# A change to a kernel

A Trainium2 kernel in Tile. Each change is traced through the code before it is run; then its result is given, and at the end why.

## The inputs

From the reference program:

~~~python
D_MODEL = 1024
BATCH = 1
SEQ = 256
DEPTH = 1
MEM_LEN = 256
NSA_HEADS = 8
NSA_GROUPS = 2
NSA_HPG = NSA_HEADS // NSA_GROUPS
NSA_DH = D_MODEL // 16
NSA_WIDTH = NSA_HEADS * NSA_DH
KV_WIDTH = NSA_GROUPS * NSA_DH
CMP_LEN = 32
CMP_STRIDE = 16
SEL_BLOCK = 64
SEL_TOP = 16
WINDOW = 512
NSA_QBLOCK = 64
CONV_WIDTH = D_MODEL // 2
CONV_K = 31
GLA_HEADS = 4
GLA_DK = D_MODEL // 16
GLA_DV = D_MODEL // 8
GLA_RANK = 16
GLA_TAU = 16.0
GLA_CHUNK = 64
REL_BUCKETS = 32
REL_MAX_DIST = 128
XA_HEADS = 4
XA_DH = D_MODEL // XA_HEADS
N_EXPERTS = 32
TOP_K = 4
D_EXPERT = D_MODEL
SWIGLU_ALPHA = 1.702
SWIGLU_LIMIT = 7.0
MOE_BLOCK = 128
N_BRANCH = 3
BRANCH_WIDTH = D_MODEL // 2
DEEPNORM_ALPHA = (2 * DEPTH) ** 0.25
DEEPNORM_BETA = (8 * DEPTH) ** -0.25
IN_SIZES = (NSA_WIDTH, 6 * KV_WIDTH, 3 * NSA_HEADS, 2 * CONV_WIDTH,
            GLA_HEADS * GLA_DK, GLA_HEADS * GLA_DK, GLA_HEADS * GLA_DV, GLA_RANK,
            GLA_HEADS * GLA_DV, N_BRANCH * D_MODEL)
~~~

The reference program's inputs, by name, type and shape:

~~~text
x: float32 [1, 256, 1024]
mem: float32 [1, 256, 1024]
rel_bias: float32 [32, 8]
w_in: float32 [1, 1024, 6952]
cmp_pe: float32 [1, 2, 32, 64]
cmp_w1: float32 [1, 2, 32, 64, 64]
cmp_b1: float32 [1, 2, 64]
cmp_w2: float32 [1, 2, 64, 64]
conv_w: float32 [1, 31, 512]
conv_b: float32 [1, 512]
conv_norm_g: float32 [1, 512]
conv_norm_b: float32 [1, 512]
gla_gate_w: float32 [1, 16, 256]
gla_gate_b: float32 [1, 256]
gla_norm_g: float32 [1, 128]
w_branch: float32 [1, 3, 512, 1024]
w_out: float32 [1, 1024, 1024]
xa_wq: float32 [1, 1024, 1024]
xa_wkv: float32 [1, 1024, 2048]
xa_wo: float32 [1, 1024, 1024]
router_w: float32 [1, 1024, 32]
router_b: float32 [1, 32]
expert_w_gu: float32 [1, 32, 1024, 2048]
expert_b_gu: float32 [1, 32, 2048]
expert_w_down: float32 [1, 32, 1024, 1024]
expert_b_down: float32 [1, 32, 1024]
norm_g: float32 [1, 3, 1024]
norm_b: float32 [1, 3, 1024]
~~~

## The kernel

This version passes the check below. Parts that the changes do not touch are left out, as marked.

~~~python
import math
from contextlib import ExitStack
import numpy as np
import concourse.bass as bass
import concourse.tile as tile
from concourse import mybir
import concourse._compat as _compat
def _warn_once_fixed(msg, *args, **kwargs):
    kwargs.pop("level", None)
_compat.warn_once_per_call_stack = _warn_once_fixed
_compat.log.warn_once_per_call_stack = _warn_once_fixed
try:
    bass.log.warn_once_per_call_stack = _warn_once_fixed
except Exception:
    pass
F32 = mybir.dt.float32
F32R = mybir.dt.float32r
I32 = mybir.dt.int32
U32 = mybir.dt.uint32
AF = mybir.ActivationFunctionType
ALU = mybir.AluOpType
AX = mybir.AxisListType
ENG = mybir.EngineType
PSUM = bass.MemoryType.PSUM
DRAM = bass.MemoryType.DRAM
P = 128
S = 256
D = 1024
E = 32
CAP = 64
ALPHA = 2.0 ** 0.25
NEG = -1.0e30
TAPS = 31
NCMP = 15
R0 = 6
RM = 12
class Front:
    def __init__(self, tc, I, dbg):
        self.tc, self.nc, self.I, self.dbg = tc, tc.nc, I, dbg
    def dump(self, name, ap):
        if self.dbg and name in self.dbg:
            self.nc.sync.dma_start(self.dbg[name], ap)
    def copy(self, out, in_, scale=1.0):
        self.nc.scalar.activation(out, in_, AF.Copy, scale=scale)
    def split(self, h, l, src):
        self.copy(h, src)
        self.nc.vector.tensor_sub(l, src, h.bitcast(F32))
    def transpose(self, out, in_):
        k = in_.shape[0]
        self.nc.tensor.transpose(out, in_, self.ident[0:k, 0:k])
    def bank(self):
        return self.ps_s.tile([P, 512], F32, name="s")
    def wslot(self, w, r0, c0, n, pair=False):
        t = self.ring.tile([P, 4, 512], F32, name="w")
        self.nc.sync.dma_start(t[:, :, :n], w[r0:r0 + 512, c0:c0 + n].rearrange("(j p) c -> p j c", p=P))
        h = self.wsp.tile([P, 4, 512], F32R, name="wh")
        l = self.wsp.tile([P, 4, 512], F32R, name="wl")
        if pair:
            for j in range(4):
                hv, lv = (a[:, j, :].rearrange("p (i g d) -> p i g d", i=4, g=2) for a in (h, l))
                self.split(hv, lv, t[:, j, :].rearrange("p (g i d) -> p i g d", g=2, i=4))
        else:
            self.split(h[:, :, :n], l[:, :, :n], t[:, :, :n])
        return h, l
    def project(self, w, c0, n, outs, x, nslots=2, pair=False):
        nc = self.nc
        xh, xl = x
        nb = 1 + max(o[0] for o in outs)
        banks = []
        for b in range(nb):
            bk = self.ps_b.tile([P, 512], F32, name="big")
            banks.append(bk)
        seen = set()
        for s in range(nslots):
            wh, wl = self.wslot(w, s * 512, c0, n, pair)
            for j in range(4):
                kt = s * 4 + j
                last = kt == nslots * 4 - 1
                for o in outs:
                    b, off = o[0], o[1]
                    if o[2] == 'T':
                        ops = ((o[3](wh, j), xh[:, kt, :]), (o[3](wh, j), xl[:, kt, :]), (o[3](wl, j), xh[:, kt, :]))
                        dst = banks[b][:, off:off + S]
                    else:
                        t = o[4]
                        ts = slice(t * P, t * P + P)
                        a, z = o[3]
                        ops = ((xh[:, kt, ts], wh[:, j, a:z]), (xh[:, kt, ts], wl[:, j, a:z]), (xl[:, kt, ts], wh[:, j, a:z]))
                        dst = banks[b][:, off:off + z - a]
                    for i, (l, r) in enumerate(ops):
                        nc.tensor.matmul(dst, l, r, start=(b not in seen), stop=(last and i == 2), skip_group_check=True)
                        seen.add(b)
        return banks
    @staticmethod
    def col(a):
        return lambda w, j: w[:, j, a:a + P]
    def projT(self, w, c0, x, nslots=2, pair=False):
        return self.project(w, c0, 512, [(m // 2, (m % 2) * S, 'T', self.col(m * P)) for m in range(4)], x, nslots, pair)
    def projN(self, w, c0, x, nslots=2):
        return self.project(w, c0, 512, [(t, 0, 'N', (0, 512), t) for t in range(2)], x, nslots)
    def to_T(self, pool, nat, nk, name, nbufs=None):
        h = pool.tile([P, nk, S], F32R, name=name + "h", bufs=nbufs)
        l = pool.tile([P, nk, S], F32R, name=name + "l", bufs=nbufs)
        for k2 in range(nk // 2):
            b = self.bank()
            for k in range(2):
                for t in range(2):
                    self.transpose(b[:, k * S + t * P:k * S + t * P + P],
                                   nat[:, t, (k2 * 2 + k) * P:(k2 * 2 + k) * P + P])
            v = b[:].rearrange("p (k t) -> p k t", k=2)
            self.split(h[:, 2 * k2:2 * k2 + 2, :], l[:, 2 * k2:2 * k2 + 2, :], v)
        return h, l
    def bcast_rows(self, dst, src):
        n = src.shape[-1]
        self.nc.scalar.dma_start(dst, bass.AP(tensor=src.tensor, offset=src.offset, ap=[[0, P], [1, n]]))
    def consts(self, cst):
        nc, I = self.nc, self.I
        self.ident = cst.tile([P, P], F32, name="ident")
        self.ones = cst.tile([P, P], F32, name="ones")
        nc.vector.memset(self.ones[:], 1.0)
        nc.gpsimd.affine_select(out=self.ident[:], in_=self.ones[:], pattern=[[-1, P]], compare_op=ALU.is_equal,
                                fill=0.0, base=0, channel_multiplier=1)
        self.nhalf = cst.tile([P, 8], F32, name="nhalf")
        nc.vector.memset(self.nhalf[:], -0.5)
    def rpow(self, pool, out, in_, eps, n):
        v = pool.tile([P, 8], F32, name="rp")
        self.nc.vector.tensor_scalar_add(v[:, :n], in_, eps)
        self.nc.gpsimd.tensor_tensor(out=out, in0=v[:, :n], in1=self.nhalf[:, :n], op=ALU.pow)
    def norm(self, pool, r, out, gb):
        nc = self.nc
        st = pool.tile([P, 2, 6], F32, name="st")
        for c in range(2):
            nc.vector.bn_stats(st[:, c, :], r[:, c * 512:c * 512 + 512])
        mv = pool.tile([P, 2], F32, name="mv")
        nc.vector.bn_aggr(mv[:], st[:])
        rs = pool.tile([P, 1], F32, name="rs")
        self.rpow(pool, rs[:], mv[:, 1:2], 1e-5, 1)
        nc.vector.tensor_scalar(out, r, mv[:, 0:1], rs[:, 0:1], op0=ALU.subtract, op1=ALU.mult)
        nc.vector.tensor_mul(out, out, gb[:, 0, :])
        nc.vector.tensor_add(out, out, gb[:, 1, :])
    def rel_table(self, pool):
        nc, I = self.nc, self.I
        rel = pool.tile([33, 8], F32, name="rel")
        nc.vector.memset(rel[:], NEG)
        nc.scalar.dma_start(rel[0:32, :], I['rel_bias'])
        oh = pool.tile([33, 512], F32, name="oh")
        nc.scalar.dma_start(oh[:], I['onehot'])
        q = pool.tile([P, 8, 512], F32, name="relq")
        for h in range(8):
            b = self.bank()
            nc.tensor.matmul(b[:], rel[:, h:h + 1].to_broadcast([33, P]), oh[:], start=True, stop=True)
            if h % 2:
                nc.vector.tensor_copy(q[:, h, :], b[:])
            else:
                self.copy(q[:, h, :], b[:])
        skew = self.dram.tile([P, 8, 512], F32, name="skew")
        nc.scalar.dma_start(skew[:], q[:])
        return skew
    def rel_wide(self, wide, skew):
        d = skew[:]
        self.nc.scalar.dma_start(wide[:], bass.AP(tensor=d.tensor, offset=d.offset + 127,
                                                  ap=[[8 * 512 - 1, P], [512, 8], [1, 384]]))
    def conv_in(self, pool):
        nc, I = self.nc, self.I
        w = I['w_in']
        rows = pool.tile([34, 512], F32, name="crow")
# ... lines 167 to 170 left out
        self.cp = cp = pool.tile([P, 4, 34], F32, name="cp")
# ... lines 172 to 175 left out
        u = pool.tile([P, 4, 30 + S], F32, name="cu")
        nc.vector.memset(u[:, :, 0:30], 0.0)
        sg = pool.tile([P, 4, S], F32, name="csg")
# ... lines 179 to 186 left out
    def conv_out(self, pool, opool):
        nc = self.nc
        u, cp = self.cu, self.cp
        y = pool.tile([P, 4, S], F32, name="cy")
# ... lines 191 to 195 left out
        omean = pool.tile([P, P], F32, name="omean")
# ... lines 197 to 201 left out
        sq = pool.tile([P, 4, S], F32, name="csg")
# ... lines 203 to 207 left out
        rs = pool.tile([P, 2], F32, name="crs")
# ... lines 209 to 215 left out
        sg = pool.tile([P, 4, S], F32, name="csg")
        nc.scalar.activation(sg[:], y[:], AF.Sigmoid)
        nc.vector.tensor_mul(y[:], y[:], sg[:])
        h = opool.tile([P, 4, S], F32R, name="boh")
        l = opool.tile([P, 4, S], F32R, name="bol")
        self.split(h[:], l[:], y[:])
        self.dump('conv', y[:])
        return h, l
    def gla_in(self, keep, pool):
        nc, I = self.nc, self.I
        w = I['w_in']
        self.gq = pool.tile([P, 2, S], F32, name="gq")
        self.gk = pool.tile([P, 2, S], F32, name="gk")
# ... lines 229 to 231 left out
        self.gv = pool.tile([P, 2, 512], F32, name="gv")
# ... lines 233 to 235 left out
        gg = pool.tile([P, P], F32, name="gg")
        self.bcast_rows(gg[:], I['gla_norm_g'])
        self.sgr = pool.tile([P, 2, 512], F32, name="sgr")
# ... lines 239 to 244 left out
    def misc_in(self, keep, pool):
        nc, I = self.nc, self.I
        w = I['w_in']
        mw = pool.tile([P, 8, 40], F32, name="mw")
        nc.scalar.dma_start(mw[:, :, 0:16], w[:, 3352:3368].rearrange("(j p) c -> p j c", p=P))
        nc.scalar.dma_start(mw[:, :, 16:40], w[:, 1280:1304].rearrange("(j p) c -> p j c", p=P))
        mh = pool.tile([P, 8, 40], F32R, name="mh")
        ml = pool.tile([P, 8, 40], F32R, name="ml")
# ... lines 253 to 262 left out
        ga = pool.tile([P, 2, 16], F32, name="ga")
        nc.vector.tensor_copy(ga[:], v[:, :, 0:16])
        self.ng = keep.tile([P, 2, 8, 3], F32, name="ng")
# ... lines 266 to 269 left out
        gaT = pool.tile([16, S], F32, name="gaT")
        nc.vector.tensor_copy(gaT[:], b[0:16, 0:S])
        gw = pool.tile([16, S], F32, name="gw")
# ... lines 273 to 276 left out
        z = pool.tile([P, 2, S], F32, name="gz")
        for m in range(2):
            nc.vector.tensor_scalar_add(z[:, m, :], b[:, m * S:m * S + S], self.rowc[:, m:m + 1])
        az = pool.tile([P, 2, S], F32, name="ge")
# ... lines 281 to 284 left out
        self.gB = pool.tile([P, 2, 2, P], F32, name="gB")
# ... lines 286 to 289 left out
    def gla(self, pool, opool):
        nc, I = self.nc, self.I
        lm = pool.tile([P, 6, P], I32, name="lm")
        nc.scalar.dma_start(lm[:], I['levels'])
        at = pool.tile([P, 2, 4, P], F32, name="gat")
        ax = pool.tile([P, 2, 2, P], F32, name="gax")
        nc.vector.memset(at[:], 0.0)
        B = self.gB[:].rearrange("p m t s -> p (m t s)")
        q = self.gq[:].rearrange("p m t -> p (m t)")
        k = self.gk[:].rearrange("p m t -> p (m t)")
        for lev in range(-1, 8):
            if lev < 0:
                L = R = None
            else:
# ... lines 304 to 306 left out
                dd = pool.tile([P, 512], F32, name="gd", bufs=2)
                xx = pool.tile([P, 512], F32, name="gx", bufs=3)
# ... lines 309 to 353 left out
        oc = pool.tile([P, 2, 512], F32, name="goc")
        for t in range(2):
# ... lines 356 to 362 left out
            ss = pool.tile([P, 4], F32, name="gss")
            junk = pool.tile([P, P], F32, name="junk")
# ... lines 365 to 367 left out
            rs = pool.tile([P, 4], F32, name="grs")
# ... lines 369 to 373 left out
        self.dump('gla', oc[:])
        return self.to_T(opool, oc, 4, "bo")
    def nsa_in(self, pool):
        nc, I = self.nc, self.I
        w = I['w_in']
        self.nq = pool.tile([P, 4, S], F32, name="nq")
# ... lines 380 to 382 left out
        pe = pool.tile([16, 2, P], F32, name="pe")
        for kv in range(2):
            nc.scalar.dma_start(pe[:, kv, :], I['cmp_pe'][kv].rearrange("(a b) d -> a (b d)", b=2))
        b = self.bank()
        for kv in range(2):
            self.transpose(b[:, kv * 16:kv * 16 + 16], pe[:, kv, :])
        peT = pool.tile([P, 2, 16], F32, name="peT")
        nc.vector.tensor_copy(peT[:], b[:, 0:32].rearrange("p (a l) -> p a l", a=2))
        b = self.project(w, 512, 512, [(0, 0, 'T', self.col(0)), (0, S, 'T', self.col(P)), (1, 0, 'T', self.col(2 * P)),
                                       (1, S, 'N', (384, 512), 0), (1, S + P, 'N', (384, 512), 1)], self.x)
        self.nk = pool.tile([P, 2, S], F32, name="nk")
        self.nv = pool.tile([P, 2, 2, P], F32, name="nv")
        blk = pool.tile([P, 2, 16, 2, NCMP], F32, name="blk")
        for kv in range(2):
            for g in range(2):
                for lp in range(2):
                    src = b[0][g * 64:g * 64 + 64, kv * S + lp:kv * S + lp + 1]
                    src = bass.AP(tensor=src.tensor, offset=src.offset, ap=[src.ap[0], [2, 16], [16, NCMP]])
                    rr = slice(lp * 64, lp * 64 + 64)
                    nc.vector.tensor_add(blk[rr, kv, :, g, :], src, peT[rr, kv, :, None].to_broadcast([64, 16, NCMP]))
        self.copy(self.nk[:, 0, :], b[1][:, 0:S])
        self.copy(self.nv[:, 0], b[1][:, S:].rearrange("p (t c) -> p t c", t=2))
# ... lines 405 to 407 left out
        w1 = self.ring.tile([P, 2, 16, 64], F32, name="w")
        for kv in range(2):
            nc.sync.dma_start(w1[:, kv], I['cmp_w1'][kv].rearrange("(a b) d e -> (b d) a e", b=2))
        w2 = pool.tile([P, 64], F32, name="cw2")
        nc.scalar.dma_start(w2[:], I['cmp_w2'].rearrange("k d e -> (k d) e"))
        b = self.bank()
        for kv in range(2):
            for a in range(16):
                nc.tensor.matmul(b[kv * 64:kv * 64 + 64, 0:30], w1[:, kv, a, :], blk[:, kv, a].rearrange("p g c -> p (g c)"),
                                 start=(a == 0), stop=(a == 15), skip_group_check=True)
        y = pool.tile([P, 30], F32, name="cmy")
        nc.vector.tensor_scalar_add(y[:], b[:, 0:30], self.rowc[:, 2:3])
        t2 = pool.tile([P, 30], F32, name="cmt")
# ... lines 421 to 433 left out
        self.kc = pool.tile([P, NCMP], F32, name="kc")
        nc.vector.tensor_copy(self.kc[:], b[:, 0:NCMP])
        self.vc = pool.tile([NCMP, P], F32, name="vc")
        nc.vector.tensor_copy(self.vc[:], b2[0:NCMP, 0:P])
    def nsa(self, pool, opool, wide):
        nc = self.nc
        oa = pool.tile([P, 2, 512], F32, name="noa")
        for t in range(2):
            ts = slice(t * P, t * P + P)
            for br in range(3):
                acc = self.bank()
                sums = pool.tile([P, 8], F32, name="nsum")
                for g in range(2):
# ... lines 447 to 451 left out
                    s = pool.tile([P, 4, 16] if br == 0 else [P, 4, S], F32, name="nsc" if br == 0 else "ns", bufs=3)
# ... lines 453 to 462 left out
                    mx = pool.tile([P, 4], F32, name="nmx")
# ... lines 464 to 470 left out
                    for j in range(1 if br == 0 else t + 1):
# ... lines 472 to 475 left out
                        pt = pool.tile([P, 4, P], F32, name="npt", bufs=3)
# ... lines 477 to 486 left out
                cf = pool.tile([P, 8], F32, name="ncf")
# ... lines 488 to 496 left out
                else:
                    tmp = pool.tile([P, 8, 64], F32, name="ntmp")
                    nc.vector.tensor_mul(tmp[:], av, cb)
                    nc.vector.tensor_add(ov, ov, tmp[:])
        self.dump('nsa', oa[:])
        return self.to_T(opool, oa, 4, "bo")
    def merge(self, pool, merged, br, o, first, last, mh, ml):
        nc, I = self.nc, self.I
        for half in range(2):
            g = pool.tile([P, 4, S], F32, name="mg")
# ... lines 507 to 510 left out
            for i in range(2):
# ... lines 512 to 516 left out
                else:
                    nc.vector.tensor_mul(gi, gi, v)
                    nc.vector.tensor_add(merged[:, ms, :], merged[:, ms, :], gi)
                if last:
                    self.split(mh[:, ms, :], ml[:, ms, :], merged[:, ms, :])
    def out_norm(self, pool, w, o, res, out, gb):
# ... lines 523 to 525 left out
        for c in range(4):
            bk = self.ps_b.tile([P, 512], F32, name="big")
# ... lines 528 to 543 left out
    def mem_kv(self, pool, kT, v):
        nc, I = self.nc, self.I
        mem = self.ring.tile([P, 2, D], F32, name="w")
# ... lines 547 to 556 left out
    def xattn(self, pool, x1, kT, v):
        nc, I = self.nc, self.I
        x1T = self.to_T(pool, x1, 8, "xo")
        q = pool.tile([P, 8, S], F32, name="xq")
# ... lines 561 to 564 left out
        pt = pool.tile([P, 4, 2, S], F32, name="xpt")
        for t in range(2):
            ts = slice(t * P, t * P + P)
            p = pool.tile([P, 4, S], F32, name="xp", bufs=2)
            mx = pool.tile([P, 4], F32, name="xmx", bufs=2)
            sm = pool.tile([P, 4], F32, name="xsm", bufs=2)
# ... lines 571 to 584 left out
            for h in range(4):
                nc.vector.tensor_scalar_mul(p[:, h, :], p[:, h, :], sm[:, h:h + 1])
            for mt in range(2):
                b = self.bank()
                for h in range(4):
                    self.transpose(b[:, h * P:h * P + P], p[:, h, mt * P:mt * P + P])
                src = b[:].rearrange("p (h q) -> p h q", h=4)
                if mt:
                    self.copy(pt[:, :, mt, ts], src)
                else:
                    nc.vector.tensor_copy(pt[:, :, mt, ts], src)
        oh = pool.tile([P, 8, S], F32R, name="xoh")
        ol = pool.tile([P, 8, S], F32R, name="xol")
        for h in range(4):
            b = self.bank()
            for dt in range(2):
                for mt in range(2):
                    nc.tensor.matmul(b[:, dt * S:dt * S + S], v[:, mt, h * S + dt * P:h * S + dt * P + P], pt[:, h, mt, :],
                                     start=(mt == 0), stop=(mt == 1))
            self.split(oh[:, 2 * h:2 * h + 2, :], ol[:, 2 * h:2 * h + 2, :], b[:].rearrange("p (k t) -> p k t", k=2))
        return oh, ol
class Moe:
    def __init__(self, f, ring_of):
        self.f, self.nc, self.tc, self.I = f, f.nc, f.tc, f.I
        self.ring_of = ring_of
    def route(self, cst, wk, x2):
        nc, I, f = self.nc, self.I, self.f
        rw = wk.tile([P, 8, E], F32, name="rw", bufs=1)
        nc.scalar.dma_start(rw[:], I['router_w'].rearrange("(j p) e -> p j e", p=P))
        rb = wk.tile([P, E], F32, name="rb", bufs=1)
        f.bcast_rows(rb[:], I['router_b'])
        ioe = cst.tile([P, E], F32, name="ioe")
        nc.gpsimd.iota(ioe[:], pattern=[[1, E]], base=0, channel_multiplier=0, allow_small_or_imprecise_dtypes=True)
        tri = wk.tile([P, P], F32, name="tri", bufs=1)
        nc.gpsimd.affine_select(out=tri[:], in_=f.ones[:], pattern=[[1, P]], compare_op=ALU.is_gt, fill=0.0, base=0,
                                channel_multiplier=-1)
        xT = wk.tile([P, 8, S], F32, name="x2T", bufs=1)
        for k2 in range(4):
            b = f.bank()
            for k in range(2):
                for t in range(2):
                    f.transpose(b[:, k * S + t * P:k * S + t * P + P], x2[:, t, (k2 * 2 + k) * P:(k2 * 2 + k) * P + P])
            src = b[:].rearrange("p (k t) -> p k t", k=2)
            if k2 % 2:
                nc.vector.tensor_copy(xT[:, 2 * k2:2 * k2 + 2, :], src)
            else:
                f.copy(xT[:, 2 * k2:2 * k2 + 2, :], src)
        self.G = G = cst.tile([P, 2, E], F32, name="G")
        M = wk.tile([P, 2, E], F32, name="M", bufs=1)
        for t in range(2):
            b = f.bank()
            for kt in range(8):
                nc.tensor.matmul(b[:, 0:E], xT[:, kt, t * P:t * P + P], rw[:, kt, :], start=(kt == 0), stop=(kt == 7))
            lg = wk.tile([P, E], F32, name="lg")
            nc.vector.tensor_add(lg[:], b[:, 0:E], rb[:])
            m8 = wk.tile([P, 8], F32, name="m8")
            nc.vector.max(m8[:], lg[:])
            i8 = wk.tile([P, 8], U32, name="i8")
            nc.vector.max_index(i8[:], m8[:], lg[:])
            fi = wk.tile([P, 4], F32, name="fi")
            nc.vector.tensor_copy(fi[:], i8[:, 0:4])
            nm = wk.tile([P, 1], F32, name="nm")
            nc.vector.tensor_scalar_mul(nm[:], m8[:, 0:1], -1.0)
            ex = wk.tile([P, 4], F32, name="ex")
            sm = wk.tile([P, 1], F32, name="sm")
            nc.scalar.activation(ex[:], m8[:, 0:4], AF.Exp, bias=nm[:, 0:1], accum_out=sm[:])
            nc.vector.reciprocal(sm[:], sm[:])
            nc.vector.tensor_scalar_mul(ex[:], ex[:], sm[:, 0:1])
            for k in range(4):
                if k == 0:
                    nc.vector.tensor_scalar(G[:, t, :], ioe[:], fi[:, 0:1], ex[:, 0:1], op0=ALU.is_equal, op1=ALU.mult)
                    nc.vector.tensor_scalar(M[:, t, :], ioe[:], fi[:, 0:1], None, op0=ALU.is_equal)
                else:
                    tg = wk.tile([P, E], F32, name="tg")
                    nc.vector.tensor_scalar(tg[:], ioe[:], fi[:, k:k + 1], ex[:, k:k + 1], op0=ALU.is_equal, op1=ALU.mult)
                    nc.vector.tensor_add(G[:, t, :], G[:, t, :], tg[:])
                    nc.vector.scalar_tensor_tensor(M[:, t, :], ioe[:], fi[:, k:k + 1], M[:, t, :], op0=ALU.is_equal, op1=ALU.add)
        self.posm = posm = cst.tile([P, 2, E], F32, name="posm")
        b = f.bank()
        nc.tensor.matmul(b[:, 0:E], tri[:], M[:, 0, :], start=True, stop=True)
        nc.tensor.matmul(b[:, E:2 * E], tri[:], M[:, 1, :], start=True, stop=False)
        nc.tensor.matmul(b[:, E:2 * E], f.ones[:], M[:, 0, :], start=False, stop=True)
        nc.tensor.matmul(b[0:1, 2 * E:3 * E], f.ones[:, 0:1], M[:, 0, :], start=True, stop=False)
        nc.tensor.matmul(b[0:1, 2 * E:3 * E], f.ones[:, 0:1], M[:, 1, :], start=False, stop=True)
        nc.vector.tensor_scalar_add(posm[:], b[:, 0:2 * E].rearrange("p (t e) -> p t e", t=2), 1.0)
        nc.vector.tensor_mul(posm[:], posm[:], M[:])
        nc.vector.tensor_scalar_add(posm[:], posm[:], -1.0)
        self.cnt = cst.tile([1, E], I32, name="cnt")
        nc.vector.tensor_copy(self.cnt[:], b[0:1, 2 * E:3 * E])
    def load(self, e):
        W = []
        for k in range(8):
            w = self.ring_of()
            self.nc.sync.dma_start(w[:].rearrange("p a b -> p (a b)"), self.I['expert_w_gu'][e, k * P:k * P + P, :])
            W.append(w[:].rearrange("p a b -> p (a b)"))
        for k in range(4):
            w = self.ring_of()
            self.nc.sync.dma_start(w[:].rearrange("p a b -> p (a b)").rearrange("p (j d) -> p j d", j=2),
                                   self.I['expert_w_down'][e, k * 2 * P:(k + 1) * 2 * P, :].rearrange("(j p) d -> p j d", p=P))
            W.append(w[:].rearrange("p a b -> p (a b)"))
        return W
    def setup(self, cst, wk, pm, y, x2h, x2l):
        nc, I, f = self.nc, self.I, self.f
        self.y, self.wk, self.pm, self.x2h, self.x2l = y, wk, pm, x2h, x2l
        self.io = cst.tile([P, CAP], F32, name="io")
        nc.gpsimd.iota(self.io[:], pattern=[[1, CAP]], base=0, channel_multiplier=0, allow_small_or_imprecise_dtypes=True)
        self.bg = cst.tile([P, 2 * D], F32, name="bg")
        nc.gpsimd.memset(self.bg[:], 0.0)
        nc.scalar.dma_start(self.bg[0:E, :], I['expert_b_gu'])
        bd = wk.tile([P, D], F32, name="bd", bufs=1)
        nc.gpsimd.memset(bd[:], 0.0)
        nc.scalar.dma_start(bd[0:E, :], I['expert_b_down'])
        GT = wk.tile([P, 2, P], F32, name="GT", bufs=1)
        nc.gpsimd.memset(GT[:], 0.0)
        b = pm.tile([P, 512], F32, name="m")
        for t in range(2):
            f.transpose(b[0:E, t * P:t * P + P], self.G[:, t, :])
        nc.vector.tensor_copy(GT[0:E], b[0:E, 0:S].rearrange("p (t q) -> p t q", t=2))
        for t in range(2):
            for c in range(2):
                nc.tensor.matmul(y[:, t, c, :], GT[:, t, :], bd[:, c * 512:c * 512 + 512], start=True, stop=False,
                                 skip_group_check=True)
    def block(self, e, blk, W, last):
        nc, f, wk, pm, y = self.nc, self.f, self.wk, self.pm, self.y
        pe = wk.tile([P, 2, CAP], F32R, name="pe")
        for t in range(2):
            nc.vector.tensor_scalar(pe[:, t, :], self.io[:], float(CAP * blk), self.posm[:, t, e:e + 1], op0=ALU.add,
                                    op1=ALU.is_equal)
        pf = pe[:].bitcast(F32)
        pg = wk.tile([P, 2, 2, CAP], F32, name="pg")
        for t in range(2):
            nc.vector.tensor_scalar_mul(pg[:, t], pf[:, t, None, :].to_broadcast([P, 2, CAP]), self.G[:, t, e:e + 1])
        b = pm.tile([P, 512], F32, name="m")
        for t in range(2):
            f.transpose(b[:, t * P:t * P + P], pg[:, t].rearrange("p a s -> p (a s)"))
        pgT = wk.tile([P, 2, P], F32, name="pgT")
        f.copy(pgT[:], b[:, 0:S].rearrange("p (t q) -> p t q", t=2))
        b = pm.tile([P, 512], F32, name="m")
        for d in range(8):
            ds_ = slice(d * P, d * P + P)
            for i, (x, t) in enumerate(((self.x2h, 0), (self.x2l, 0), (self.x2h, 1), (self.x2l, 1))):
                nc.tensor.matmul(b[:, d * CAP:d * CAP + CAP], x[:, t, ds_], pe[:, t, :], start=(i == 0), stop=(i == 3))
        xT = wk.tile([P, 8, CAP], F32, name="xT")
        nc.vector.tensor_copy(xT[:], b[:].rearrange("p (d s) -> p d s", d=8))
        gu = self.pgu.tile([P, 2, 512], F32, name="gu")
        for k in range(9):
            for c in range(4):
                h, j = c % 2, c // 2
                cs = slice(c * 512, c * 512 + 512)
                if k == 0:
                    l, r = f.ident[:, e:e + 1].to_broadcast([P, CAP]), self.bg[:, cs]
                else:
                    l, r = xT[:, k - 1, :], W[k - 1][:, cs]
                nc.tensor.matmul(gu[64 * h:64 * h + 64, j, :], l, r, start=(k == 0), stop=(k == 8), skip_group_check=True)
        gc = wk.tile([P, 512], F32, name="gc")
        nc.vector.tensor_scalar_min(gc[:], gu[:, 0, :], 7.0)
        sg = wk.tile([P, 512], F32, name="sg")
        nc.scalar.activation(sg[:], gc[:], AF.Sigmoid, scale=1.702)
        uc = wk.tile([P, 512], F32, name="uc")
        nc.vector.tensor_scalar(uc[:], gu[:, 1, :], 7.0, -7.0, op0=ALU.min, op1=ALU.max)
        nc.vector.tensor_mul(gc[:], gc[:], sg[:])
        nc.vector.scalar_tensor_tensor(uc[:], uc[:], 1.0, gc[:], op0=ALU.add, op1=ALU.mult)
        b = pm.tile([P, 512], F32, name="m")
        for j in range(4):
            f.transpose(b[:, j * P:j * P + P], uc[:, j * P:j * P + P])
        hT = wk.tile([P, 4, 2, CAP], F32, name="hT")
        nc.vector.tensor_copy(hT[:], b[:].rearrange("p (j h s) -> p j h s", j=4, h=2))
        pd = self.pgu.tile([P, 512], F32, name="pd")
        for k in range(8):
            h, j = k // 4, k % 4
            for c in range(2):
                nc.tensor.matmul(pd[64 * c:64 * c + 64, :], hT[:, j, h, :],
                                 W[8 + k // 2][:, (k % 2) * D + c * 512:(k % 2) * D + c * 512 + 512],
                                 start=(k == 0), stop=(k == 7), skip_group_check=True)
        ye = wk.tile([P, 512], F32, name="ye")
        f.copy(ye[:], pd[:])
        for t in range(2):
            for c in range(2):
                nc.tensor.matmul(y[:, t, c, :], pgT[64 * c:64 * c + 64, t, :], ye[64 * c:64 * c + 64, :], start=False,
                                 stop=last, skip_group_check=True)
    def run(self, ne=E):
        nc, tc = self.nc, self.tc
        for e in range(ne):
            W = self.load(e)
            self.block(e, 0, W, e == ne - 1)
            n = nc.values_load(self.cnt[0:1, e:e + 1], engines=[ENG.PE, ENG.Activation, ENG.DVE], min_val=0, max_val=S)
            with tc.If(n > CAP):
                self.block(e, 1, W, e == ne - 1)
                with tc.If(n > 2 * CAP):
                    self.block(e, 2, W, e == ne - 1)
                    self.block(e, 3, W, e == ne - 1)
def hybrid_layer(tc, I, out, dbg=None, stop=None, ne=E):
    nc = tc.nc
    f = Front(tc, I, dbg)
    left, right = "left", "right"
    with ExitStack() as top:
        cst = top.enter_context(tc.tile_pool(name="cst", bufs=1))
        f.ring = top.enter_context(tc.tile_pool(name="ring", bufs=R0, side="right"))
        f.dram = top.enter_context(tc.tile_pool(name="dram", bufs=1, space=DRAM))
        f.consts(cst)
        front = ExitStack()
        f.ps_b = front.enter_context(tc.tile_pool(name="ps_b", bufs=4, space=PSUM))
        f.ps_s = front.enter_context(tc.tile_pool(name="ps_s", bufs=4, space=PSUM))
        f.wsp = front.enter_context(tc.tile_pool(name="wsp", bufs=2))
        mix = ExitStack()
        keep = mix.enter_context(tc.tile_pool(name="keep", bufs=1))
        xn = f.ring.tile([P, 2, D], F32, name="w")
        xv = I['x'].rearrange("(t p) d -> p t d", p=P)
        for t in range(2):
            nc.sync.dma_start(xn[:, t, :], xv[:, t, :])
        f.x = f.to_T(keep, xn, 8, "x")
        rows3 = keep.tile([3, P], F32, name="rows3")
        nc.scalar.dma_start(rows3[0:2, :], I['gla_gate_b'].rearrange("a (m p) -> (a m) p", p=P))
        nc.scalar.dma_start(rows3[2:3, :], I['cmp_b1'].rearrange("k d -> (k d)")[None, :])
        f.rowc = keep.tile([P, 3], F32, name="rowc")
        b = f.bank()
        f.transpose(b[:, 0:3], rows3[:])
        nc.vector.tensor_copy(f.rowc[:], b[:, 0:3])
        with tc.tile_pool(name="relp", bufs=1) as relp:
            skew = f.rel_table(relp)
        outs = mix.enter_context(tc.tile_pool(name="outs", bufs=2))
        conv = ExitStack()
        glap = conv.enter_context(tc.tile_pool(name="glap", bufs=1))
        convp = conv.enter_context(tc.tile_pool(name="convp", bufs=1))
        f.conv_in(convp)
        f.misc_in(keep, glap)
        f.gla_in(keep, glap)
        ob = f.conv_out(convp, outs)
        oc = f.gla(glap, outs)
        conv.close()
        nsap = ExitStack()
        np_ = nsap.enter_context(tc.tile_pool(name="nsap", bufs=1, reuse_waits="tile"))
        wide = np_.tile([P, 8, 384], F32, name="wide")
        f.rel_wide(wide, skew)
        f.nsa_in(np_)
        mgp = nsap.enter_context(tc.tile_pool(name="mgp", bufs=2, reuse_waits="tile"))
        merged = keep.tile([P, 8, S], F32, name="merged")
        f.merge(mgp, merged, 1, ob, True, False, None, None)
        oa = f.nsa(np_, outs, wide)
        f.merge(mgp, merged, 2, oc, False, False, None, None)
        mh = keep.tile([P, 8, S], F32R, name="xh")
        ml = keep.tile([P, 8, S], F32R, name="xl")
        f.merge(mgp, merged, 0, oa, False, True, mh, ml)
        nsap.close()
        x2pool = top.enter_context(tc.tile_pool(name="x2p", bufs=1, side="right", reuse_waits="tile"))
        x2h = x2pool.tile([P, 2, D], F32R, name="x2h")
        x2l = x2pool.tile([P, 2, D], F32R, name="x2l")
        x1p = ExitStack()
        x1 = x1p.enter_context(tc.tile_pool(name="x1p", bufs=1, side="right", reuse_waits="tile")).tile([P, 2, D], F32, name="x1")
        with tc.tile_pool(name="resp", bufs=1, reuse_waits="tile") as rp:
            gb = rp.tile([P, 2, D], F32, name="gb")
            f.bcast_rows(gb[:, 0, :], I['norm_g'][0:1, :])
            f.bcast_rows(gb[:, 1, :], I['norm_b'][0:1, :])
            res = rp.tile([P, 2, D], F32, name="res")
            nc.scalar.dma_start(res[:], xv)
            f.out_norm(rp, I['w_out'], (mh, ml), res, x1, gb)
        f.dump('x1', x1[:])
        mix.close()
        xa = ExitStack()
        xap = xa.enter_context(tc.tile_pool(name="xap", bufs=1, reuse_waits="tile"))
        kT = xap.tile([P, 8, S], F32, name="kT")
        v = xap.tile([P, 2, D], F32, name="v")
        f.mem_kv(xap, kT, v)
        o = f.xattn(xap, x1, kT, v)
        gb = xap.tile([P, 2, D], F32, name="xgb")
        f.bcast_rows(gb[:, 0, :], I['norm_g'][1:2, :])
        f.bcast_rows(gb[:, 1, :], I['norm_b'][1:2, :])
        x2 = xap.tile([P, 2, D], F32, name="x2")
        f.out_norm(xap, I['xa_wo'], o, x1, x2, gb)
        f.dump('x2', x2[:])
        for t in range(2):
            f.split(x2h[:, t, :], x2l[:, t, :], x2[:, t, :])
        seq = [0]
        moe = Moe(f, None)
        with tc.tile_pool(name="rtp", bufs=2, reuse_waits="tile") as rtp:
            moe.route(cst, rtp, x2)
        xa.close()
        x1p.close()
        front.close()
        mo = ExitStack()
        mcst = mo.enter_context(tc.tile_pool(name="mcst", bufs=1, reuse_waits="tile"))
        wk = mo.enter_context(tc.tile_pool(name="wk", bufs=2, reuse_waits="tile"))
        moe.pgu = mo.enter_context(tc.tile_pool(name="pgu", bufs=1, space=PSUM))
        pm = mo.enter_context(tc.tile_pool(name="pm", bufs=1, space=PSUM))
        yp = mo.enter_context(tc.tile_pool(name="yp", bufs=1, space=PSUM))
        y = yp.tile([P, 2, 2, 512], F32, name="y")
        with tc.tile_pool(name="stp", bufs=1, reuse_waits="tile") as stp:
            moe.setup(mcst, stp, pm, y, x2h, x2l)
        moe.wk = wk
        rm = ExitStack()
        rmp = rm.enter_context(tc.tile_pool(name="rmp", bufs=RM, reuse_waits="tile"))
        def ring_of():
            i = seq[0] % (R0 + RM)
            seq[0] += 1
            if i < R0:
                w = f.ring.tile([P, 4, 512], F32, name="w")
            else:
                w = rmp.tile([P, 4, 512], F32, name="w2")
            return w
        moe.ring_of = ring_of
        moe.run(ne)
        rm.close()
        with tc.tile_pool(name="fin", bufs=2, reuse_waits="tile") as fp:
            gb = fp.tile([P, 2, D], F32, name="fgb", bufs=1)
            f.bcast_rows(gb[:, 0, :], I['norm_g'][2:3, :])
            f.bcast_rows(gb[:, 1, :], I['norm_b'][2:3, :])
            for t in range(2):
                r = fp.tile([P, D], F32, name="fr")
                o = fp.tile([P, D], F32, name="fo")
                for c in range(2):
                    cs = slice(c * 512, c * 512 + 512)
                    nc.vector.scalar_tensor_tensor(r[:, cs], x2h[:, t, cs].bitcast(F32), ALPHA, y[:, t, c, :],
                                                   op0=ALU.mult, op1=ALU.add)
                    nc.vector.scalar_tensor_tensor(r[:, cs], x2l[:, t, cs].bitcast(F32), ALPHA, r[:, cs],
                                                   op0=ALU.mult, op1=ALU.add)
                f.norm(fp, r[:], o[:], gb)
                nc.sync.dma_start(out[t * P:t * P + P, :], o[:])
        mo.close()
_INS = ['x', 'mem', 'rel_bias', 'w_in', 'cmp_pe', 'cmp_w1', 'cmp_b1', 'cmp_w2', 'conv_w', 'conv_b', 'conv_norm_g',
        'conv_norm_b', 'gla_gate_w', 'gla_gate_b', 'gla_norm_g', 'w_branch', 'w_out', 'xa_wq', 'xa_wkv', 'xa_wo',
        'router_w', 'router_b', 'expert_w_gu', 'expert_b_gu', 'expert_w_down', 'expert_b_down', 'norm_g', 'norm_b']
_ROWS = {'conv_b', 'conv_norm_g', 'conv_norm_b', 'gla_gate_b', 'gla_norm_g', 'router_b'}
def _constants():
    m = np.arange(512)
    dist = 255 - m
    n = np.maximum(dist, 0)
    ratio = np.log(np.maximum(n, 1).astype(np.float32) / np.float32(16)) / np.float32(math.log(8))
    large = 16 + (ratio * np.float32(16)).astype(np.int32)
    bucket = np.where(n < 16, n, np.minimum(large, 31))
    bucket = np.where(dist < 0, 32, bucket)
    onehot = (np.arange(33)[:, None] == bucket[None, :]).astype(np.float32)
    s, t = np.arange(P)[:, None], np.arange(P)[None, :]
    levels = [s == t]
    for lev in range(5):
        w = 1 << lev
        levels.append((s // (2 * w) == t // (2 * w)) & (s % (2 * w) < w) & (t % (2 * w) >= w))
    levels = np.ascontiguousarray(np.stack(levels, 1).astype(np.int32))
    return {'onehot': onehot, 'levels': levels}
def _arrays(inputs):
    arrays = {}
    for name in _INS:
        a = np.ascontiguousarray(inputs[name])
        if name != 'rel_bias':
            a = a[0]
        if name in _ROWS:
            a = a[None, :]
        arrays[name] = np.ascontiguousarray(a)
    arrays.update(_constants())
    return arrays
def kernel(**inputs):
    import concourse.bacc as _bacc
    import concourse.tile as _tile
    from concourse.bass_utils import run_bass_kernel_spmd as _run
    nc = _bacc.Bacc("TRN2", target_bir_lowering=False, num_devices=1)
    arrays, aps = {}, {}
    for name, a in _arrays(inputs).items():
        arrays[f"in_{name}_dram"] = a
        aps[name] = nc.dram_tensor(f"in_{name}_dram", a.shape, mybir.dt.from_np(a.dtype), kind="ExternalInput").ap()
    out = nc.dram_tensor("out_0_dram", (1, S, D), F32, kind="ExternalOutput").ap()
    with _tile.TileContext(nc) as tc:
        hybrid_layer(tc, aps, out[0])
    r = _run(nc, [arrays], core_ids=[0])
    return r.results[0]["out_0_dram"]
~~~

## The check

Each version is built for the chip and then run in the instruction-level simulator with its race detector on. The run must end, and the outputs must be finite and agree with the reference within bounds. A version can fail by a data race, a semaphore race, a deadlock, NaN or inf, wrong values, a read of memory that it has not written, or a refusal by the build. The simulator fills memory that was never written with NaN and refuses most reads of bytes that still belong to an earlier tile. Tile gives a tile its slot at its first write; tiles of one tag take their slots in the order in which the code first writes them, while other ready work may be reordered; a deadlock over slots is found when the kernel is built. The race detector takes semaphore waits and drains, with what follows from them, as order. Queue order serves between TensorE's matmuls and transposes, except in the row-tile case below; on another engine it does not order a compute instruction's write after an earlier compute instruction's read, whatever the distance. It also counts as data races, when nothing orders them, two engines on one PSUM bank and 32-partition quadrant, reads included; two matmuls from different row tiles of one tiling mode into one bank and quadrant; and two Pool instructions in which different Q7 cores both read or both write the same 16 partitions, the cores being counted from each operand's start partition. A wait on an engine's compute instruction covers its earlier compute instructions. Most reads of SBUF or PSUM bytes last written under another tensor's name are refused, padding included.

## Change 1, to the kernel above

~~~diff
--- before.py
+++ after.py
@@ -33,7 +33,7 @@
 TAPS = 31
 NCMP = 15
 R0 = 6
-RM = 12
+RM = 11
 class Front:
     def __init__(self, tc, I, dbg):
         self.tc, self.nc, self.I, self.dbg = tc, tc.nc, I, dbg
@@ -704,8 +704,8 @@
             for c in range(2):
                 nc.tensor.matmul(y[:, t, c, :], GT[:, t, :], bd[:, c * 512:c * 512 + 512], start=True, stop=False,
                                  skip_group_check=True)
-    def block(self, e, blk, W, last):
-        nc, f, wk, pm, y = self.nc, self.f, self.wk, self.pm, self.y
+    def maps(self, e, blk):
+        nc, wk = self.nc, self.wk
         pe = wk.tile([P, 2, CAP], F32R, name="pe")
         for t in range(2):
             nc.vector.tensor_scalar(pe[:, t, :], self.io[:], float(CAP * blk), self.posm[:, t, e:e + 1], op0=ALU.add,
@@ -714,18 +714,26 @@
         pg = wk.tile([P, 2, 2, CAP], F32, name="pg")
         for t in range(2):
             nc.vector.tensor_scalar_mul(pg[:, t], pf[:, t, None, :].to_broadcast([P, 2, CAP]), self.G[:, t, e:e + 1])
+        return pe, pg
+    def gather(self, pe, pg):
+        nc, f, wk, pm = self.nc, self.f, self.wk, self.pm
         b = pm.tile([P, 512], F32, name="m")
         for t in range(2):
             f.transpose(b[:, t * P:t * P + P], pg[:, t].rearrange("p a s -> p (a s)"))
-        pgT = wk.tile([P, 2, P], F32, name="pgT")
+        pgT = wk.tile([P, 2, P], F32, name="pgT", bufs=4)
         f.copy(pgT[:], b[:, 0:S].rearrange("p (t q) -> p t q", t=2))
         b = pm.tile([P, 512], F32, name="m")
         for d in range(8):
             ds_ = slice(d * P, d * P + P)
             for i, (x, t) in enumerate(((self.x2h, 0), (self.x2l, 0), (self.x2h, 1), (self.x2l, 1))):
                 nc.tensor.matmul(b[:, d * CAP:d * CAP + CAP], x[:, t, ds_], pe[:, t, :], start=(i == 0), stop=(i == 3))
-        xT = wk.tile([P, 8, CAP], F32, name="xT")
-        nc.vector.tensor_copy(xT[:], b[:].rearrange("p (d s) -> p d s", d=8))
+        return pgT, b
+    def xT_of(self, b):
+        xT = self.wk.tile([P, 8, CAP], F32, name="xT", bufs=4)
+        self.nc.vector.tensor_copy(xT[:], b[:].rearrange("p (d s) -> p d s", d=8))
+        return xT
+    def up(self, e, W, xT):
+        nc, f = self.nc, self.f
         gu = self.pgu.tile([P, 2, 512], F32, name="gu")
         for k in range(9):
             for c in range(4):
@@ -736,6 +744,9 @@
                 else:
                     l, r = xT[:, k - 1, :], W[k - 1][:, cs]
                 nc.tensor.matmul(gu[64 * h:64 * h + 64, j, :], l, r, start=(k == 0), stop=(k == 8), skip_group_check=True)
+        return gu
+    def act(self, gu):
+        nc, f, wk, pm = self.nc, self.f, self.wk, self.pm
         gc = wk.tile([P, 512], F32, name="gc")
         nc.vector.tensor_scalar_min(gc[:], gu[:, 0, :], 7.0)
         sg = wk.tile([P, 512], F32, name="sg")
@@ -749,7 +760,10 @@
             f.transpose(b[:, j * P:j * P + P], uc[:, j * P:j * P + P])
         hT = wk.tile([P, 4, 2, CAP], F32, name="hT")
         nc.vector.tensor_copy(hT[:], b[:].rearrange("p (j h s) -> p j h s", j=4, h=2))
-        pd = self.pgu.tile([P, 512], F32, name="pd")
+        return hT
+    def down(self, e, W, hT, pgT, last):
+        nc, f, wk, pm, y = self.nc, self.f, self.wk, self.pm, self.y
+        pd = pm.tile([P, 512], F32, name="m")
         for k in range(8):
             h, j = k // 4, k % 4
             for c in range(2):
@@ -762,17 +776,33 @@
             for c in range(2):
                 nc.tensor.matmul(y[:, t, c, :], pgT[64 * c:64 * c + 64, t, :], ye[64 * c:64 * c + 64, :], start=False,
                                  stop=last, skip_group_check=True)
+    def block(self, e, blk, W, last):
+        pgT, b = self.gather(*self.maps(e, blk))
+        self.down(e, W, self.act(self.up(e, W, self.xT_of(b))), pgT, last)
     def run(self, ne=E):
         nc, tc = self.nc, self.tc
+        pgT, b = self.gather(*self.maps(0, 0))
+        xT = self.xT_of(b)
         for e in range(ne):
             W = self.load(e)
-            self.block(e, 0, W, e == ne - 1)
+            last = e == ne - 1
+            if not last:
+                m = self.maps(e + 1, 0)
+            gu = self.up(e, W, xT)
+            if not last:
+                pgT1, b = self.gather(*m)
+            hT = self.act(gu)
+            if not last:
+                xT = self.xT_of(b)
+            self.down(e, W, hT, pgT, last)
+            if not last:
+                pgT = pgT1
             n = nc.values_load(self.cnt[0:1, e:e + 1], engines=[ENG.PE, ENG.Activation, ENG.DVE], min_val=0, max_val=S)
             with tc.If(n > CAP):
-                self.block(e, 1, W, e == ne - 1)
+                self.block(e, 1, W, last)
                 with tc.If(n > 2 * CAP):
-                    self.block(e, 2, W, e == ne - 1)
-                    self.block(e, 3, W, e == ne - 1)
+                    self.block(e, 2, W, last)
+                    self.block(e, 3, W, last)
 def hybrid_layer(tc, I, out, dbg=None, stop=None, ne=E):
     nc = tc.nc
     f = Front(tc, I, dbg)
@@ -865,7 +895,7 @@
         mcst = mo.enter_context(tc.tile_pool(name="mcst", bufs=1, reuse_waits="tile"))
         wk = mo.enter_context(tc.tile_pool(name="wk", bufs=2, reuse_waits="tile"))
         moe.pgu = mo.enter_context(tc.tile_pool(name="pgu", bufs=1, space=PSUM))
-        pm = mo.enter_context(tc.tile_pool(name="pm", bufs=1, space=PSUM))
+        pm = mo.enter_context(tc.tile_pool(name="pm", bufs=2, space=PSUM))
         yp = mo.enter_context(tc.tile_pool(name="yp", bufs=1, space=PSUM))
         y = yp.tile([P, 2, 2, 512], F32, name="y")
         with tc.tile_pool(name="stp", bufs=1, reuse_waits="tile") as stp:
@@ -882,7 +912,8 @@
                 w = rmp.tile([P, 4, 512], F32, name="w2")
             return w
         moe.ring_of = ring_of
-        moe.run(ne)
+        with tc.manual_schedule():
+            moe.run(ne)
         rm.close()
         with tc.tile_pool(name="fin", bufs=2, reuse_waits="tile") as fp:
             gb = fp.tile([P, 2, D], F32, name="fgb", bufs=1)
~~~

### Trace

1. The hunks in order.
- `RM` goes from 12 to 11, so `ring_of` cycles over 6 + 11 = 17 weight slots.
- `block` is cut into `maps` (tags `pe`, `pg`), `gather` (two `m` tiles, `pgT` with bufs=4), `xT_of` (`xT` with bufs=4), `up` (`gu`), `act` (`gc`, `sg`, `uc`, one `m`, `hT`) and `down` (`pd`, now from `pm` under tag `m`, then `ye` and `y`).
- `run` is pipelined. The maps and gather of expert e+1 are issued around expert e's `up` and `act`.
- `pm` gets bufs=2.
- `moe.run` is wrapped in `tc.manual_schedule()`.

2. PSUM space. Before: `gu` 2 banks, `pd` 1, `m` 1, `y` 4, which makes 8. After: `gu` 2, `m` 2, `y` 4, again 8. The sum is exactly the partition's 8 banks.

3. SBUF space. `pgT` is 2·128·4 = 1024 bytes, so two more slots add 2048. `xT` is 8·64·4 = 2048 bytes, so two more add 4096. One `w2` slot fewer frees 4·512·4 = 8192. The net change is 2048 bytes less.

4. Names in the cut functions. `maps` uses nc, wk, `self.io`, `self.posm` and `self.G`. `gather` unpacks nc, f, wk and pm. `up` needs nc, f, e and W, and all are present. `act` unpacks f and pm for its transposes. `down` receives pgT and hT and unpacks y. `self.wk` is `stp` during `setup`, but `moe.wk = wk` runs before `run`, so no tile is asked of the closed pool. `self.pm` was set in `setup`. `pgu` is set before `run`.

5. The `m` slots by hand. Do two slots suffice when one gather result is held open? Number the tiles: setup 0; prologue 1 (transposes, read by the pgT copy) and 2 (gather, read by `xT_of`). Trip e=0: gather(1) takes 3 and 4. Tile 3 is released by `f.copy(pgT...)`. Tile 4 stays held until `xT = self.xT_of(b)`, which comes after `act`. `act` takes 5 and needs one slot: tile 3's is free once the copy is done, and that copy precedes it in code. hT's copy frees 5. `xT_of` frees 4. `down` takes 6, and a slot is free. A taken overflow branch adds four tiles per block, at most two live, with no outer `m` held, because b was already consumed. Trip 15 repeats this. Trip 31 skips gather and uses only two. No cycle appears.

6. `gu` has one buffer. up(0) writes it and act(0) reads it through `gc` and `uc`. The overflow block's `up` and up(1) come later in code. gather(1), lying between up(0) and act(0), does not need `gu`. No circular wait.

7. `pe` and `pg`, bufs=2. maps(0) is consumed by gather(0), and maps(1) by gather(1), before any If. At most two are live. The branch's own maps find the outer ones consumed.

8. `pgT` and `xT` across the If. pgT(e+1) is written before `tc.If` in trip e and read in `down` of trip e+1, after gather(e+2) has written another. The branches contain three further pgT tiles per trip, so each trip allocates four. Were slots handed out by strict rotation, pgT(e+2) would want the slot of pgT(e+1), still to be read by down(e+1), and manual order would deadlock. Does that arise? Tile allocates slots from a pool of free ones, each released after its last accessor. At gather(e+2) only pgT(e+1) is live and three slots are free, so no wait on down(e+1) is needed. For `xT`, up(e+1) reads xT(e+1) before `xT_of` for e+2, so even rotation is harmless there.

9. Does a branch overwrite the held values? pgT(e+1) and xT(e+1) still have readers ahead, so their slots are not in the free set when blocks 1 to 3 allocate. In Python, `block` binds its own local pgT and b, so `run`'s names survive. `pgT = pgT1` happens after `down` and before the If, and `down` got expert e's pgT. Trip 0 uses pgT(0), trip 1 uses pgT(1), and trip 31 uses pgT(31) gathered in trip 30. xT follows: up(e) is called before xT is rebound. Expert indices stop at e+1 = 31.

10. Weight ring. load(e) takes 12 tiles in a cycle of 17. load(0) takes positions 0–11. load(1) takes 12–16 and then 0–6, which wait for up(0), `down(0)` and the branch blocks of expert 0. Those all stand earlier in code than load(1), and W(e) has no reader after trip e. The prefetch of e+1 touches x2h, x2l, posm and G, and no weights. The sync queue stalls only on earlier work.

11. PSUM written bits. `pd` in an `m` bank starts with `start=(k == 0)` for c=0 (partitions 0–63) and for c=1 (64–127). The PSUM page of the Trainium skill states that first_mm clears the bank only on the quadrants written, so the two groups are independent, as they were in the old bank. In the gather, the eight column groups of a bank run one after another, each closed before the next start. `y` matmuls keep `start=False` after setup's start. Interleaving gather(e+1) puts nothing into y's banks.

12. Row tiles. In `down` the y matmuls contract over 64 partitions at 64c and write bank (t, c), so row tile 0 and row tile 64 never share a bank. Every matmul or transpose into an `m` bank, `pd` included, contracts over 128 partitions, so sharing that bank brings no row-tile clash.

13. Engines on one bank. `m` is now read by ACT (pgT and ye copies) and by DVE (xT and hT). Each tile has one reader, and the next tile in its slot waits on the release of the previous one, so PE's rewrite follows it. The PSUM operands are reads for ACT and DVE only, with fp32 data, which is legal.

14. Branch engines. The branch body uses PE, ACT and DVE only, which matches the `values_load` list. A write before the If and a read after it (xT: DVE to PE; pgT: ACT to PE) is an ordinary tile dependency, for which Tile emits the wait. Under manual order nothing is emitted ahead of its producer.

15. Arithmetic. Values and accumulation order per expert are unchanged. y still receives expert 0, its overflow, then expert 1. `stop=last` falls on the same calls.

16. Weighing. No certain fault was met. The riskiest new access is pgT(e+1) held over the If while up to three branch tiles and gather(e+2) take slots. It is closed by `bufs=4` with allocation from free slots. Next is the open gather bank across `act`, closed by pm's second buffer and by `f.copy(pgT...)` freeing the first. The remaining doubt is a slot deadlock under manual order. The forecast is that the version passes.

Verdict before the run: it passes the check (chance of passing: 82 in 100).

### Result

The version passed the check.

## Why change 1 passed

A near version deadlocked:

~~~text
DeadlockException: Deadlock detected!
Tile pgT_4482 (needed by I-4472, BassTileConditionalBlock from kernel.py::801) is waiting for a slot of tag 'pgT' (without tag= or offset=, a tile's tag is its name) of pool 'wk' (bufs=2); only 1 of that tag's slots is held (by pgT_4385), but this control-flow block can't start until as many are free as its body uses.
Tile w_4849 (needed by I-4850, InstDMACopy from kernel.py::678) is waiting for a slot of tag 'w' (without tag= or offset=, a tile's tag is its name) of pool 'ring' (bufs=6); all of that tag's slots are held by w_4315, w_4317, w_4319, w_4321, w_4323, w_4325.
[cut]
~~~

From that version to this one:

~~~diff
--- before.py
+++ after.py
@@ -34,5 +34,5 @@
 NCMP = 15
 R0 = 6
-RM = 12
+RM = 11
 class Front:
     def __init__(self, tc, I, dbg):
@@ -721,5 +721,5 @@
         for t in range(2):
             f.transpose(b[:, t * P:t * P + P], pg[:, t].rearrange("p a s -> p (a s)"))
-        pgT = wk.tile([P, 2, P], F32, name="pgT")
+        pgT = wk.tile([P, 2, P], F32, name="pgT", bufs=4)
         f.copy(pgT[:], b[:, 0:S].rearrange("p (t q) -> p t q", t=2))
         b = pm.tile([P, 512], F32, name="m")
@@ -730,5 +730,5 @@
         return pgT, b
     def xT_of(self, b):
-        xT = self.wk.tile([P, 8, CAP], F32, name="xT")
+        xT = self.wk.tile([P, 8, CAP], F32, name="xT", bufs=4)
         self.nc.vector.tensor_copy(xT[:], b[:].rearrange("p (d s) -> p d s", d=8))
         return xT
~~~

The place most easily broken is the prefetched pair held across `with tc.If(n > CAP):`. In each trip but the last, `pgT1` and `xT` for expert e+1 are written before the If and read after it, in the next trip's `down` and `up`. The If's body calls `block` three times (1, then 2 and 3 nested), so it writes three `pgT` and three `xT` tiles. The near version's message gives the rule: a control-flow block "can't start until as many are free as its body uses".

With `bufs=2` in the near version, `pgT_4385` held one slot, so one was free. The message shows that the body uses more than that one. The holder is likely the prefetched tile: its last reader, `down` of the next expert, stands behind the If under `tc.manual_schedule()`. The weight load also waits on `w` slots, all six held, likely by weights that the blocked If still reads. That closes the cycle.

With `bufs=4` on `pgT`, one held plus three for the body is exactly four. The same count holds for `xT`; the message does not name `xT`, so its fault at two slots is likely. Of the other tags, those of which the body takes new tiles have nothing held at the If: gather(e+1) has consumed `pe` and `pg`, `xT_of(b)` has drained the open `m` bank, and `act` has read `gu`.

On a chip. No chip run of this version is shown, and a pass in the simulator leaves that open.

The trace in hindsight. Steps 8 and 9 decided it: pgT(e+1) stays live over the If, and three branch tiles plus one held make four. The reason is incomplete, though. Step 9 says the held slots "are not in the free set when blocks 1 to 3 allocate", and step 8 counts free slots at gather(e+2); neither asks how many must be free before the If may start. Counted tile by tile, the three blocks run in turn and two slots would have looked enough, yet the near version deadlocked. Step 16 credits `bufs=4` to "allocation from free slots", which is true as far as it goes; the message's rule, about the block's start, is missing from it. The pass settles the doubt over a slot deadlock under manual order for this version, and the `m` count of step 5 for the build.

To carry over. When a change holds a tile across a Tile `If`, add the tiles of that tag written in the whole body, nested blocks included, to those held over it, and see that `bufs` covers the sum. That is a safe count, not a shown minimum: the kernel before the change passed with three `pgT` tiles in the body and two slots, as nothing was held over the If. The message shows that the block waits for its slots before it starts.
